# A change to a kernel

A Trainium2 kernel in Tile for eight cores. Each change is traced through the code before it is run; then its result is given, and at the end why.

## The inputs

From the reference program:

~~~python
D_MODEL = 1024
BATCH = 1
SEQ = 512
DEPTH = 1
CHUNK = 128
RET_HEADS = 4
RET_DK = 128
RET_DV = 256
RET_QK_W = RET_HEADS * RET_DK
RET_V_W = RET_HEADS * RET_DV
SGU_GROUPS = 4
SGU_W = 1024
SGU_GW = SGU_W // SGU_GROUPS
D_FF = 2816
CONV_W = 3
ROPE_BASE = 10000.0
EPS = 1e-6
IN_SPLITS = (RET_QK_W, RET_QK_W, RET_V_W, RET_V_W, SGU_W, SGU_W, D_MODEL, D_MODEL)
IN_W = sum(IN_SPLITS)
kernel_name = "hybrid_retention_sgu_convffn_block"
_drawn_inputs = setup_float32
def setup_float32(seed: int = 0) -> dict:
    key = jax.random.key(0)
    ks = jax.random.split(key, 20)
    f32 = jnp.float32
    nrm = lambda k, shape, s: jax.random.normal(k, shape, f32) * s
    gamma0 = 1.0 - 2.0 ** (-5.0 - np.arange(RET_HEADS, dtype=np.float32))
    logit0 = jnp.asarray(np.log(gamma0) - np.log1p(-gamma0), f32)
    return {
        "x": nrm(ks[0], (BATCH, SEQ, D_MODEL), 1.0),
        "g_pre_mix": 1.0 + nrm(ks[1], (D_MODEL,), 0.05),
        "w_in": nrm(ks[2], (D_MODEL, IN_W), D_MODEL ** -0.5),
        "ret_decay_logit": logit0[None, :] + nrm(ks[3], (2, RET_HEADS), 0.1),
        "sgu_ln_g": 1.0 + nrm(ks[4], (SGU_W,), 0.05),
        "sgu_ln_b": nrm(ks[5], (SGU_W,), 0.02),
        "w_spatial": nrm(ks[6], (SGU_GROUPS, CHUNK, CHUNK), CHUNK ** -0.5),
        "b_spatial": nrm(ks[7], (SGU_GROUPS, CHUNK), 0.02),
        "w_ret_o": nrm(ks[8], (RET_V_W, D_MODEL), RET_V_W ** -0.5),
        "w_sgu_o": nrm(ks[9], (SGU_W, D_MODEL), SGU_W ** -0.5),
        "w_out": nrm(ks[10], (D_MODEL, D_MODEL), D_MODEL ** -0.5),
        "g_post_mix": 1.0 + nrm(ks[11], (D_MODEL,), 0.05),
        "g_pre_ffn": 1.0 + nrm(ks[12], (D_MODEL,), 0.05),
        "w_up": nrm(ks[13], (D_MODEL, 2 * D_FF), D_MODEL ** -0.5),
        "conv_w": nrm(ks[14], (CONV_W, 2 * D_FF), CONV_W ** -0.5),
        "conv_b": nrm(ks[15], (2 * D_FF,), 0.02),
        "w_down": nrm(ks[16], (D_FF, D_MODEL), D_FF ** -0.5),
        "g_post_ffn": 1.0 + nrm(ks[17], (D_MODEL,), 0.05),
    }
def setup_float32(seed=0):
    import zlib
    import numpy as np
    out = dict(_drawn_inputs(seed))
    spreads = {}
    factors = {'sgu_ln_b': 4.193, 'b_spatial': 4.633, 'conv_b': 3.396}
    for name, (base, spread) in spreads.items():
        noise = np.random.default_rng([zlib.crc32(name.encode()), seed]).standard_normal(out[name].shape)
        drawn = base * np.exp(spread * noise) if base else spread * noise
        out[name] = __import__('jax').numpy.asarray(drawn.astype(out[name].dtype))
    for name, factor in factors.items():
        out[name] = (out[name] * factor).astype(out[name].dtype)
    return out
def setup_inputs():
    return {k: jnp.asarray(v).astype(jnp.bfloat16) for k, v in setup_float32(0).items()}
~~~

## The kernel

This version passes the check below.

~~~python
import math
import numpy as np
import ml_dtypes
import concourse.bass as bass
import concourse.tile as tile
from concourse.libnrt import PhysicalAddress, get_dma_mask_from_physical, logical_to_physical_core_id
from concourse import mybir
BF = mybir.dt.bfloat16
F32 = mybir.dt.float32
AF = mybir.ActivationFunctionType
OP = mybir.AluOpType
P = 128
S = 512
D = 1024
NCORE = 8
T = S // NCORE
FF = 2816
FFC = FF // NCORE
EPS = 1e-6
ALL8 = ("core_a", "core_b", "hbm")
PAIR = ("core_a", "core_b")
def input_shard_spec():
    return {
        "x": (None, ALL8, None),
        "ret_decay_logit": (None, PAIR),
        "sgu_ln_g": (ALL8,),
        "sgu_ln_b": (ALL8,),
        "w_sgu_o": (None, ALL8),
        "w_spatial": (PAIR, None, None),
        "b_spatial": (PAIR, None),
    }
def _rope_tables():
    half = 64
    inv = (1.0 / (10000.0 ** (np.arange(half, dtype=np.float32) / half))).astype(np.float32)
    ang = np.arange(S, dtype=np.float32)[None, :] * inv[:, None]
    cos, sin = np.cos(ang), np.sin(ang)
    return np.concatenate([cos, sin], 1).astype(ml_dtypes.bfloat16)
def kernel(tc: tile.TileContext, ins: dict, outs: list) -> None:
    nc = tc.nc
    out = outs[0]
    x = ins["x"]
    w_in = ins["w_in"]
    V, A, G, PE = nc.vector, nc.scalar, nc.gpsimd, nc.tensor
    rope_d = nc.inline_tensor(_rope_tables(), name="rope_const")
    pid = nc.partition_id(engines=[mybir.EngineType.SP])
    head = pid // 2
    with (
        tc.tile_pool(name="w", bufs=1) as wp,
        tc.tile_pool(name="wk", bufs=2) as wk,
        tc.tile_pool(name="ps", bufs=6, space=bass.MemoryType.PSUM) as pp,
        tc.tile_pool(name="pst", bufs=2, space=bass.MemoryType.PSUM) as pt,
    ):
        def after(load, dep):
            tc.add_manual_dep(load.ins, dep.ins.name, mybir.DependencyInfo(mybir.DependencyClass.Sync, mybir.DependencyReason.DATA), reason="load pacing")
        def psum(name):
            return pp.tile([P, 512], F32, name=name, tag="ps")
        KT = [(0, 128), (128, 128), (256, 96)]
        HALF = 4 * T
        def pair(name, shape_src, shape_dst, dt=BF):
            return wp.tile(shape_src, dt, name=name + "_src"), wp.tile(shape_dst, dt, name=name + "_dst")
        eh = [pair(f"eh{i}", [P, HALF], [P, 8, HALF]) for i in range(2)]
        e0 = pair("e0", [P, 8], [P, 8, 8], F32)
        e1z = pair("e1z", [P, S], [P, 8, S])
        e1a = pair("e1a", [P, 8, T], [P, 8, T])
        e1b = pair("e1b", [P, 8, 2 * T], [P, 8, 2 * T])
        e1g = pair("e1g", [P, 8, 2 * T], [P, 8, 2 * T])
        E3K = [(0, 2), (2, 4), (4, 8)]
        e3 = [pair(f"e3{i}", [P, (b - a) * T], [P, 8, (b - a) * T]) for i, (a, b) in enumerate(E3K)]
        e4 = [pair(f"e4{i}", [n, 8, T], [n, 8, T]) for i, (o, n) in enumerate(KT)]
        every = [*eh, e0, e1z, e1a, e1b, e1g, *e3, *e4]
        P5, NB = [(0, 16), (16, 32), (32, 64), (64, 96), (96, 128)], 3
        y5 = wp.tile([P, 512], BF, name="y5")
        e5 = wp.tile([P, NCORE, 512], BF, name="e5")
        ENG = mybir.EngineType
        with tc.collective(
            replica_groups=[list(range(8))],
            shared_outs=[*(d[:] for _, d in every), e5[:]],
            sems=len(every) + len(P5),
        ) as cc, tc.manual_schedule(engines={ENG.Activation, ENG.SP, ENG.DVE, ENG.PE, ENG.Pool}):
            slot = {id(p[1]): i for i, p in enumerate(every)}
            GATHER, SCATTER = dict(repeat="R p c -> S p R c"), dict(rearrange="R p S c -> S p R c")
            def exchange(p, how):
                sem = cc.sems[slot[id(p[1])]]
                inc = cc.remote_dma_broadcast_einops(p[1][:], p[0][:], remote_sem=sem, **how)
                trig = cc.last_trigger
                cc.wait_inc(sem, inc, acquire=[p[1][:]])
                return trig
            def to_rank0():
                for arm in tc.SwitchCoreId([ENG.Pool], n=256):
                    rank = arm.logical % NCORE
                    phys = logical_to_physical_core_id(arm.logical - rank, arm.node_id_4, trn_type="TRN2") % 128
                    to = PhysicalAddress.from_phys(phys)
                    mask = get_dma_mask_from_physical(arm.pa.phys, phys)
                    for i, (lo, hi) in enumerate(P5):
                        if i < NB:
                            continue
                        sem = cc.sems[len(every) + i]
                        cc.remote_dma(e5[lo:hi, rank, :], y5[lo:hi], remote_sem=sem, pid=to.pnc, routing_id=to.rid, dma_engine_mask=mask)
                        if rank == 0:
                            cc.wait_inc(sem, 4 * 16 + 4 * 8, acquire=[e5[lo:hi]])
                    for i, (lo, hi) in enumerate(P5[:NB]):
                        inc = cc.remote_dma_broadcast_einops(e5[lo:hi], y5[lo:hi], remote_sem=cc.sems[len(every) + i], **GATHER)
                        cc.wait_inc(cc.sems[len(every) + i], inc, acquire=[e5[lo:hi]])
            ones = wp.tile([P, P], BF, name="ones")
            V.memset(ones[:], 1.0)
            warm = wp.tile([P, S], BF, name="warm")
            V.memset(warm[:], 0.0)
            lnh_t = wp.tile([P, 1], F32, name="lnh_t")
            V.memset(lnh_t[:], math.log(0.5))
            eps_t = wp.tile([P, 1], F32, name="eps_t")
            V.memset(eps_t[:], EPS)
            one_t = wp.tile([P, 1], F32, name="one_t")
            V.memset(one_t[:], 1.0)
            identf = wp.tile([P, P], F32, name="identf")
            def warm_pe(n):
                pw = psum("pw")
                for _ in range(n):
                    PE.matmul(pw[:], ones[:], warm[:], start=True, stop=True)
            lgt = wp.tile([P, 2], BF, name="lgt")
            ident = wp.tile([P, P], BF, name="ident")
            rows = wp.tile([8, P], BF, name="rows")
            rows2 = wp.tile([24, P], BF, name="rows2")
            rope = wp.tile([P, 2 * S], BF, name="rope")
            wsp = wp.tile([P, P], BF, name="wsp")
            lnrow = wp.tile([2, P], BF, name="lnrow")
            bsp = wp.tile([P, P], BF, name="bsp")
            xown = wp.tile([T, D], BF, name="xown")
            cvrow = wp.tile([4, 2, FFC], BF, name="cvrow")
            dif = wp.tile([P, 896], F32, name="dif")
            nc.sync.dma_start(xown[:], x[0, :, :])
            V.memset(ident[:], 0.0)
            G.affine_select(out=ident[:], in_=ident[:], compare_op=OP.not_equal, fill=1.0, base=0, pattern=[[-1, P]], channel_multiplier=1)
            nc.scalar.dma_start(rows[:], ins["g_pre_mix"][:].rearrange("(k p) -> k p", p=P))
            A.preload_act_table_set("natural_log_exp_and_others")
            nc.scalar.dma_start(rope[0:64, :], rope_d[:, :])
            wbig = {n: wk.tile([P, 8, D], BF, name=n + "_sb", tag="W", bufs=3) for n in ("w_ret_o", "w_out")}
            wsgu = wp.tile([P, 8, P], BF, name="wsgu")
            wv = {n: ins[n].rearrange("(k p) n -> p k n", p=P) for n in wbig}
            G.dma_start(lgt[:], ins["ret_decay_logit"].rearrange("t o -> (t o)").partition_broadcast(P))
            G.iota(dif[:], [[1, 896]], base=-384, channel_multiplier=-1, allow_small_or_imprecise_dtypes=True)
            for i, n in enumerate(("g_post_mix", "g_pre_ffn", "g_post_ffn")):
                G.dma_start(rows2[i * 8:(i + 1) * 8, :], ins[n][:].rearrange("(k p) -> k p", p=P))
            loads = []
            KC = [(k, c) for k in range(8) for c in (0, 512)]
            def load_rows(n, gate=None, kcs=KC):
                for k, c in kcs:
                    load(wbig[n][:, k, c:c + 512], wv[n][:, k, c:c + 512], 6, gate=gate if (k, c) == kcs[0] else None)
            def load(o, i, ahead=3, gate=None):
                d = nc.sync.dma_start(o, i)
                if gate is not None:
                    after(d, gate)
                if len(loads) >= ahead:
                    after(d, loads[-ahead])
                loads.append(d)
                return d
            win_v = w_in.rearrange("(k p) n -> p k n", p=P)
            offs = [4096 + pid * P, 1024 + pid * P, 3072 + pid * P, 512 + head * P, head * P, 2048 + pid * P]
            wt = wp.tile([P, 8, 2 * P], BF, name="wt_svv")
            wb = [wp.tile([P, 8, P], BF, name=f"wb{b}") for b in range(2, 6)]
            for b in range(2):
                load(wt[:, :, b * P:(b + 1) * P], win_v[:, :, bass.ds(offs[b], P)], 4)
            on256 = wp.tile([P, P], BF, name="on256")
            V.memset(on256[:], 1.0 / 256)
            mh = wp.tile([P, 4], F32, name="mh")
            V.memset(mh[:], -0.5)
            def rstd(o, i, scale):
                A.activation(o, i, AF.Ln, bias=eps_t[:], scale=scale)
                A.activation(o, o, AF.Exp, scale=-0.5)
            warm_pe(3)
            gcol = wp.tile([P, 4, 8], F32, name="gcol")
            ssx = wp.tile([T, 2], F32, name="ssx")
            rsx = wp.tile([T, 1], F32, name="rsx")
            sqa = wk.tile([T, D], BF, name="sq", tag="big", bufs=6)
            pv = pt.tile([P, 8], BF, name="pv", tag="pt")
            PE.transpose(pv[:], rows[:], ident[0:8, 0:8])
            px = pt.tile([P, 8, T], BF, name="px", tag="pt")
            for k in range(8):
                PE.transpose(px[:, k, :], xown[:, k * P:(k + 1) * P], ident[0:T, 0:T])
            A.activation(sqa[:], xown[:], AF.Square, accum_out=ssx[:, 0:1])
            A.activation(rsx[:], ssx[:, 0:1], AF.Ln, bias=eps_t[0:T, :], scale=1.0 / D)
            A.activation(rsx[:], rsx[:], AF.Exp, scale=-0.5)
            V.tensor_copy(gcol[:, 0, :], pv[:])
            xpg = wp.tile([P, 8, T], F32, name="xpg")
            V.tensor_tensor(xpg[:], px[:], gcol[:, 0, :].unsqueeze(2).broadcast_to([P, 8, T]), OP.mult)
            drs = wp.tile([T, 2, T], BF, name="drs")
            V.tensor_scalar(drs[:, 0, :], ident[0:T, 0:T], rsx[:, 0:1], None, OP.mult)
            V.scalar_tensor_tensor(drs[:, 1, :], ident[0:T, 0:T], rsx[:, 0:1], drs[:, 0, :], OP.mult, OP.subtract)
            prs = psum("prs")
            for i in range(2):
                PE.matmul(prs[:, 0:T], ones[0:T, :], drs[:, i, :], start=(i == 0), stop=(i == 1))
            warm_pe(7)
            teh = []
            for h in range(2):
                V.tensor_tensor(eh[h][0][:].rearrange("p (k t) -> p k t", k=4), xpg[:, 4 * h:4 * h + 4, :], prs[:, 0:T].unsqueeze(1).broadcast_to([P, 4, T]), OP.mult)
                teh.append(exchange(eh[h], GATHER))
            dec = wp.tile([P, 896], F32, name="dec")
            lz = wp.tile([P, 2], F32, name="lz")
            la = wp.tile([P, 2], F32, name="la")
            lg = wp.tile([P, 2], F32, name="lg")
            nlgb = wp.tile([P, 1], F32, name="nlgb")
            dmid = wp.tile([P, 2, P], F32, name="dmid")
            V.tensor_scalar(lz[:], lgt[:], 0.0, None, OP.min)
            V.scalar_tensor_tensor(la[:], lz[:], 2.0, lgt[:], OP.mult, OP.subtract)
            A.activation(la[:], la[:], AF.Exp)
            A.activation(la[:], la[:], AF.Ln, bias=one_t[:], scale=1.0)
            G.dma_start(wsp[:], ins["w_spatial"][0, :, :])
            G.dma_start(lnrow[0:1, :], ins["sgu_ln_g"][:].unsqueeze(0))
            G.dma_start(lnrow[1:2, :], ins["sgu_ln_b"][:].unsqueeze(0))
            G.dma_start(bsp[:], ins["b_spatial"][0, :].partition_broadcast(P))
            def load_block(b, gate=None):
                for h in range(2):
                    load(wb[b - 2][:, 4 * h:4 * h + 4, :], win_v[:, 4 * h:4 * h + 4, bass.ds(offs[b], P)], 4, gate=gate)
            load_block(2, teh[0])
            load_block(3)
            load_block(4)
            load_block(5)
            wg = wp.tile([P, 8, 2 * P], BF, name="wgate")
            for h in range(2):
                load(wg[:, 4 * h:4 * h + 4, :], win_v[:, 4 * h:4 * h + 4, bass.ds(5120 + pid * 256, 256)], 4)
            wsgu_v = ins["w_sgu_o"].rearrange("(k p) n -> p k n", p=P)
            for h in range(2):
                load(wsgu[:, 4 * h:4 * h + 4, :], wsgu_v[:, 4 * h:4 * h + 4, :], 5)
            nc.sync.dma_start(cvrow[0:3, :, :], ins["conv_w"].rearrange("t (h n) -> t h n", h=2)[:, :, bass.ds(pid * FFC, FFC)])
            nc.sync.dma_start(cvrow[3:4, :, :], ins["conv_b"][:].unsqueeze(0).rearrange("t (h n) -> t h n", h=2)[:, :, bass.ds(pid * FFC, FFC)])
            load_rows("w_ret_o", None, KC[:14])
            V.tensor_tensor(lg[:], lz[:], la[:], OP.subtract)
            V.tensor_scalar(nlgb[:], lg[:, 1:2], -1.0, None, OP.mult)
            mid = slice(384, 512)
            V.tensor_scalar(dmid[:, 0, :], dif[:, mid], 0.0, nlgb[:, 0:1], OP.min, OP.mult)
            V.tensor_scalar(dmid[:, 1, :], dif[:, mid], 0.0, lg[:, 0:1], OP.max, OP.mult)
            V.tensor_tensor(dmid[:, 0, :], dmid[:, 0, :], dmid[:, 1, :], OP.add)
            A.activation(dec[:, 0:384], dif[:, 0:384], AF.Exp, scale=nlgb[:])
            A.activation(dec[:, 512:896], dif[:, 512:896], AF.Exp, scale=lg[:, 0:1])
            A.activation(dec[:, mid], dmid[:, 0, :], AF.Exp)
            A.preload_act_table_set("gelu_apprx_tanh_and_others")
            xoT = wp.tile([P, 8, T], F32, name="xoT")
            hv = [eh[h][1][:].rearrange("p r (k t) -> p k r t", k=4) for h in range(2)]
            hT = wp.tile([P, 8, S], BF, name="hT")
            for k in range(8):
                V.tensor_copy(hT[:, k, :].rearrange("p (r t) -> p r t", r=8), hv[k // 4][:, k % 4, :, :])
            def proj(w, o=0):
                ps = psum("pj")
                for k in range(8):
                    PE.matmul(ps[:], w[:, k, o:o + P], hv[k // 4][:, k % 4, :, :], start=(k == 0), stop=(k == 7))
                return ps
            gsv = wp.tile([P, 4, P], F32, name="gsv")
            vt = wp.tile([P, 4, P], BF, name="vt")
            pas = [psum(f"pa{i}") for i in range(4)]
            for h in range(2):
                for i in range(4):
                    for k in range(4):
                        PE.matmul(pas[i][:, 0:256], hT[:, 4 * h + k, i * P:(i + 1) * P], wt[:, 4 * h + k, :], start=(h == 0 and k == 0), stop=(h == 1 and k == 3))
            V.tensor_copy(xoT[:], px[:])
            V.tensor_copy(identf[:], ident[:])
            bt = lambda ap: ap.unsqueeze(1).broadcast_to([P, 8, T])
            gb = lambda i, n=T: gcol[:, i, :].unsqueeze(2).broadcast_to([P, 8, n])
            sqx = wp.tile([P, 8, T], BF, name="sqx")
            sx = wp.tile([P, T], F32, name="sx")
            xg1 = wp.tile([P, 8, T], F32, name="xg1")
            xog2 = wp.tile([P, 8, T], BF, name="xog2")
            g12 = wp.tile([P, 8], F32, name="g12")
            g11 = wp.tile([P, 8], F32, name="g11")
            g1m = wp.tile([P, 8, P], BF, name="g1m")
            def colsum(sq, w=None, ks=range(8)):
                pss = psum("cs")
                for i, k in enumerate(ks):
                    PE.matmul(pss[:, 0:T], ones[:] if w is None else w[:, k, :], sq[:, k, :], start=(i == 0), stop=(i == 7))
                return pss
            for i in range(4):
                A.activation(gsv[:, i, :], pas[i][:, 0:P], AF.Gelu_apprx_tanh, accum_out=e0[0][:, 2 * i:2 * i + 1])
            for i in range(4):
                sq2 = wk.tile([P, P], F32, name="sq2", tag="sq2")
                V.tensor_tensor_reduce(sq2[:], gsv[:, i, :], gsv[:, i, :], 1.0, 0.0, OP.mult, OP.add, accum_out=e0[0][:, 2 * i + 1:2 * i + 2])
            exchange(e0, GATHER)
            for i in range(4):
                V.tensor_copy(vt[:, i, :], pas[i][:, P:256])
            V.tensor_copy(rope[64:128, 0:S], rope[0:64, 0:S])
            V.tensor_scalar(rope[64:128, S:], rope[0:64, S:], -1.0, None, OP.mult)
            def raw(ps):
                t = wk.tile([P, S], BF, name="rraw", tag="half", bufs=6)
                A.activation(t[:], ps[:], AF.Copy)
                return t
            def rotary(raw, name):
                tmp = wk.tile([P, S], BF, name="rtmp", tag="half", bufs=6)
                r = wp.tile([P, S], BF, name=name)
                V.tensor_tensor(tmp[0:64, :], raw[64:128, :], rope[64:128, S:], OP.mult)
                V.tensor_tensor(tmp[64:128, :], raw[0:64, :], rope[0:64, S:], OP.mult)
                t2 = wk.tile([P, S], BF, name="rt2", tag="half", bufs=6)
                V.tensor_tensor(t2[:], raw[:], rope[:, 0:S], OP.mult)
                V.tensor_tensor(r[:], t2[:], tmp[:], OP.add)
                return r
            pu = proj(wb[0])
            uT = wp.tile([P, S], F32, name="uT")
            A.activation(uT[:], pu[:], AF.Gelu_apprx_tanh)
            pv = pt.tile([P, 24], BF, name="pv6", tag="pt")
            PE.transpose(pv[:], rows2[:], ident[0:24, 0:24])
            V.tensor_copy(gcol[:, 1:4, :], pv[:].rearrange("p (a k) -> p a k", a=3))
            lncol = wp.tile([P, 2], F32, name="lncol")
            wspT = wp.tile([P, P], BF, name="wspT")
            bmap = wp.tile([P, P], F32, name="bmap")
            pv = pp.tile([P, P], BF, name="pv4", tag="ps")
            PE.transpose(pv[:], wsp[:], ident[:])
            V.tensor_copy(wspT[:], pv[:])
            pv = pp.tile([P, 2], BF, name="pv2", tag="ps")
            PE.transpose(pv[:], lnrow[:], ident[0:2, 0:2])
            V.tensor_copy(lncol[:], pv[:])
            ssum = wp.tile([P, 8], F32, name="ssum")
            V.tensor_reduce(ssum[:], e0[1][:].rearrange("p r c -> p c r"), mybir.AxisListType.X, OP.add)
            V.tensor_scalar(ssum[:], ssum[:], 1.0 / D, None, OP.mult)
            sv3 = ssum[:].rearrange("p (i c) -> p i c", c=2)
            var = wp.tile([P, 4], F32, name="var")
            V.tensor_tensor(var[:], sv3[:, :, 0], sv3[:, :, 0], OP.mult)
            V.tensor_tensor(var[:], sv3[:, :, 1], var[:], OP.subtract)
            V.tensor_scalar(var[:], var[:], 0.0, EPS, OP.max, OP.add)
            rsv = wp.tile([P, 4], F32, name="rsv")
            G.tensor_tensor(g12[:], gcol[:, 1, :], gcol[:, 2, :], OP.mult)
            G.tensor_tensor(g11[:], gcol[:, 1, :], gcol[:, 1, :], OP.mult)
            G.tensor_tensor(rsv[:], var[:], mh[:], OP.pow)
            G.tensor_copy(g1m[:], g11[:].unsqueeze(2).broadcast_to([P, 8, P]))
            G.tensor_tensor(xog2[:], xoT[:], gb(2), OP.mult)
            A.activation(sqx[:], xoT[:], AF.Square)
            V.tensor_tensor(xg1[:], xoT[:], gb(1), OP.mult)
            svn = wp.tile([P, 4, P], BF, name="svn")
            for i in range(4):
                V.tensor_scalar(svn[:, i, :], gsv[:, i, :], ssum[:, 2 * i:2 * i + 1], rsv[:, i:i + 1], OP.subtract, OP.mult)
            rk = raw(proj(wb[1]))
            prw = psum("prw")
            PE.matmul(prw[:, 0:P], ones[:], wspT[:], start=True, stop=True)
            V.scalar_tensor_tensor(bmap[:], prw[:, 0:P], lncol[:, 1:2], bsp[:], OP.mult, OP.add)
            kT = rotary(rk, "kT")
            st = lambda ap: ap.rearrange("p (s t) -> p s t", s=8)
            rq = raw(proj(wb[2]))
            pm = psum("pm")
            for i in range(4):
                PE.matmul(pm[:, i * P:(i + 1) * P], svn[:, i, :], wspT[:], start=True, stop=True)
            mx = wk.tile([P, 4, P], F32, name="mx", tag="big", bufs=6)
            A.activation(mx[:].rearrange("p n c -> p (n c)"), pm[:], AF.Copy, scale=lncol[:, 0:1])
            G.tensor_tensor(mx[:], mx[:], bmap[:].unsqueeze(1).broadcast_to([P, 4, P]), OP.add)
            G.tensor_tensor(e1z[0][:], mx[:].rearrange("p n c -> p (n c)"), uT[:], OP.mult)
            exchange(e1z, GATHER)
            qT = rotary(rq, "qT")
            pT = wp.tile([P, 4, S], BF, name="pT")
            b3 = e1b[0][:].rearrange("p s (a t) -> p s a t", a=2)
            bg = e1g[0][:].rearrange("p s (a t) -> p s a t", a=2)
            st = lambda ap: ap.rearrange("p (s t) -> p s t", s=8)
            pg = proj(wb[3])
            th = wk.tile([P, S], F32, name="th", tag="big", bufs=6)
            A.activation(th[:], pg[:], AF.Tanh, scale=0.5)
            scores = []
            for j in range(4):
                ps = psum("psc")
                PE.matmul(ps[:], kT[:, j * P:(j + 1) * P], qT[:], start=True, stop=True)
                scores.append(ps)
            sc3 = wk.tile([P, S], F32, name="sc3", tag="big", bufs=6)
            A.activation(sc3[:], scores[3][:], AF.Copy, scale=128.0 ** -0.5)
            G.tensor_tensor(pT[:, 3, :], sc3[:], dec[:, 0:512], OP.mult)
            for j in range(3):
                V.scalar_tensor_tensor(pT[:, j, :], scores[j][:], 128.0 ** -0.5, dec[:, 384 - P * j:896 - P * j], OP.mult, OP.mult)
            def gate(f):
                pgt = proj(wg, f * P)
                thg = wk.tile([P, S], BF, name="thg", tag="half", bufs=6)
                A.activation(thg[:], pgt[:], AF.Tanh, scale=0.5)
                return thg
            thg = gate(0)
            V.scalar_tensor_tensor(b3[:, :, 1, :], st(th[:]), 1.0, st(pg[:]), OP.add, OP.mult)
            po = psum("po")
            for j in range(4):
                PE.matmul(po[:], vt[:, j, :], pT[:, j, :], start=(j == 0), stop=(j == 3))
            o_done = A.activation(b3[:, :, 0, :], st(po[:]), AF.Copy)
            exchange(e1b, SCATTER)
            load_rows("w_ret_o", o_done, KC[14:])
            load_rows("w_out")
            wup = []
            wup_v = ins["w_up"].rearrange("(k p) (h n) -> h p k n", p=P, h=2)
            for hh in range(2):
                t = wp.tile([P, 8, FFC], BF, name=f"wup{hh}")
                load(t[:], wup_v[hh][:, :, bass.ds(pid * FFC, FFC)], 6 if hh == 0 else 4)
                wup.append(t)
            V.tensor_scalar(bg[:, :, 0, :], st(thg[:]), 0.5, 0.5, OP.mult, OP.add)
            A.preload_act_table_set("natural_log_exp_and_others")
            pg1 = proj(wg, P)
            eg1 = wk.tile([P, S], F32, name="eg1", tag="big", bufs=6)
            A.activation(eg1[:], pg1[:], AF.Exp, scale=-1.0)
            hs = [slice(0, 4), slice(4, 8)]
            a3 = e1b[1][:].rearrange("p r (a t) -> p r a t", a=2)
            osq = wk.tile([P, 8, T], BF, name="osq", tag="half", bufs=6)
            V.tensor_tensor(osq[:], a3[:, :, 0, :], a3[:, :, 0, :], OP.mult)
            o4 = a3.rearrange("p (h j) a t -> p j h a t", j=2)
            q4 = osq[:].rearrange("p (h j) t -> p j h t", j=2)
            ys = psum("ys")
            for k in range(3):
                PE.matmul(ys[:], wsgu[:, k, :], e1z[1][:, k, :], start=(k == 0), stop=False)
            ps1, ps2 = psum("ps1"), psum("ps2")
            for j in range(2):
                PE.matmul(ps1[:, 0:256], on256[:], o4[:, j, :, 0, :], start=(j == 0), stop=(j == 1))
            for j in range(2):
                PE.matmul(ps2[:, 0:256], on256[:], q4[:, j, :, :], start=(j == 0), stop=(j == 1))
            for k in range(3, 8):
                PE.matmul(ys[:], wsgu[:, k, :], e1z[1][:, k, :], start=False, stop=(k == 7))
            psx = colsum(sqx)
            gates = e1g[1][:].rearrange("p r (a t) -> p (r a) t", a=2)
            k3 = lambda ap: ap.rearrange("p (k t) -> p k t", t=T)
            musq = wk.tile([P, 256], F32, name="musq", tag="half", bufs=6)
            A.activation(musq[:], ps1[:, 0:256], AF.Square)
            A.activation(eg1[:], eg1[:], AF.Ln, bias=one_t[:], scale=1.0)
            A.activation(bg[:, :, 1, :], st(eg1[:]), AF.Exp, scale=-1.0)
            exchange(e1g, SCATTER)
            va = wk.tile([P, 256], F32, name="va", tag="half", bufs=6)
            hb = lambda ap: ap.rearrange("p (h t) -> p h t", t=T).unsqueeze(2).broadcast_to([P, ap.shape[-1] // T, 2, T])
            h4 = lambda ap: ap.rearrange("p (h j) t -> p h j t", j=2)
            zc = wk.tile([P, 8, T], BF, name="zc", tag="half", bufs=6)
            o5 = a3.rearrange("p (h j) a t -> p h j a t", j=2)
            V.scalar_tensor_tensor(va[:], musq[:], -1.0, ps2[:, 0:256], OP.mult, OP.add)
            V.tensor_scalar(va[:], va[:], 0.0, EPS, OP.max, OP.add)
            A.activation(va[:], va[:], AF.Ln)
            A.activation(va[:], va[:], AF.Exp, bias=lnh_t[:], scale=-0.5)
            A.activation(e1a[0][:], st(ys[:]), AF.Copy)
            exchange(e1a, SCATTER)
            V.tensor_tensor(h4(zc[:]), o5[:, :, :, 0, :], hb(ps1[:, 0:256]), OP.subtract)
            V.tensor_tensor(zc[:], zc[:], a3[:, :, 1, :], OP.mult)
            zr = wk.tile([P, 8, T], BF, name="zr", tag="half", bufs=6)
            for i in range(2):
                V.tensor_tensor(h4(zr[:, hs[i], :]), h4(zc[:, hs[i], :]), hb(va[:, i * 128:(i + 1) * 128]), OP.mult)
            def fmm2(pss, w, rhs, cuts):
                for lo, hi in zip(cuts, cuts[1:]):
                    for f in range(8):
                        for k in range(lo, hi):
                            PE.matmul(pss[f // 4][:, (f % 4) * T:(f % 4 + 1) * T], w[:, k, f * P:(f + 1) * P], rhs[:, k, :], start=(k == 0 and f % 4 == 0), stop=(k == 7 and f % 4 == 3))
            yr = [psum("yra"), psum("yrb")]
            fmm2(yr, wbig["w_ret_o"], zr, (0, 4, 8))
            cvcol = wp.tile([P, 2, 3, 4], F32, name="cvcol")
            pv = pt.tile([P, 2, 3, 4], BF, name="pv3", tag="pt")
            for hh in range(2):
                for m, (o, n) in enumerate(KT):
                    PE.transpose(pv[0:n, hh, m, :], cvrow[:, hh, o:o + n], ident[0:4, 0:4])
            V.tensor_copy(sx[:], psx[:, 0:T])
            ms = wk.tile([P, 8, T], F32, name="ms", tag="ms", bufs=1)
            mr = wk.tile([P, 8, T], F32, name="mr", tag="big", bufs=6)
            mg = wk.tile([P, 8, T], BF, name="mg", tag="half", bufs=6)
            G.tensor_tensor(ms[:, hs[1], :], e1a[1][:, hs[1], :], gates[:, 12:16, :], OP.mult)
            for i in range(2):
                V.tensor_tensor(mr[:, hs[i], :], k3(yr[i][:, 0:256]), gates[:, hs[i], :], OP.mult)
                if i == 0:
                    V.tensor_tensor(ms[:, hs[0], :], e1a[1][:, hs[0], :], gates[:, 8:12, :], OP.mult)
                V.tensor_tensor(mg[:, hs[i], :], mr[:, hs[i], :], ms[:, hs[i], :], OP.add)
            to = [psum("toa"), psum("tob")]
            fmm2(to, wbig["w_out"], mg, (0, 4, 6, 7, 8))
            b4 = lambda ap: ap.unsqueeze(1).broadcast_to([P, 4, T])
            gs = lambda ap: ap.unsqueeze(2).broadcast_to([P, 4, T])
            sqt = wk.tile([P, 8, T], BF, name="sqt", tag="half", bufs=6)
            xtg = wk.tile([P, 8, T], BF, name="xtg", tag="half", bufs=6)
            tgg = wk.tile([P, 8, T], BF, name="tgg", tag="half", bufs=6)
            for i in range(2):
                A.activation(sqt[:, hs[i], :], k3(to[i][:, 0:256]), AF.Square)
                V.tensor_tensor(xtg[:, hs[i], :], k3(to[i][:, 0:256]), xg1[:, hs[i], :], OP.mult)
            s1 = colsum(sqt)
            s3 = colsum(sqt, g1m)
            s2 = colsum(xtg)
            warm_pe(16)
            r1 = wk.tile([P, T], F32, name="r1", tag="rr", bufs=4)
            r1b = wk.tile([P, T], BF, name="r1b", tag="rrb")
            rr1 = wk.tile([P, T], F32, name="rr1", tag="rr", bufs=4)
            A.activation(rr1[:], s1[:, 0:T], AF.Ln, bias=eps_t[:], scale=1.0 / D)
            A.activation(r1[:], rr1[:], AF.Exp, scale=-0.5)
            A.activation(rr1[:], rr1[:], AF.Exp, scale=-1.0)
            A.activation(r1b[:], r1[:], AF.Copy)
            for i in range(2):
                V.tensor_tensor(tgg[:, hs[i], :], k3(to[i][:, 0:256]), gs(g12[:, hs[i]]), OP.mult)
            q1 = wk.tile([P, T], F32, name="q1", tag="rr", bufs=4)
            q2 = wk.tile([P, T], F32, name="q2", tag="rr2", bufs=1)
            V.scalar_tensor_tensor(q1[:], s2[:, 0:T], 2.0, r1[:], OP.mult, OP.mult)
            V.tensor_tensor(q2[:], rr1[:], s3[:, 0:T], OP.mult)
            V.tensor_tensor(q1[:], q1[:], sx[:], OP.add)
            V.tensor_tensor(q1[:], q1[:], q2[:], OP.add)
            r2 = wk.tile([P, T], F32, name="r2", tag="rr", bufs=4)
            rstd(r2[:], q1[:], 1.0 / D)
            A.preload_act_table_set("gelu_apprx_tanh_and_others")
            for i, E in ((1, G), (0, V)):
                E.tensor_tensor(tgg[:, hs[i], :], tgg[:, hs[i], :], b4(r1b[:]), OP.mult)
                E.tensor_tensor(tgg[:, hs[i], :], tgg[:, hs[i], :], xog2[:, hs[i], :], OP.add)
            te3 = []
            for i, (a, b) in enumerate(E3K):
                V.tensor_tensor(e3[i][0][:].rearrange("p (k t) -> p k t", t=T), tgg[:, a:b, :], r2[:].unsqueeze(1).broadcast_to([P, b - a, T]), OP.mult)
                te3.append(exchange(e3[i], GATHER))
            x2 = wk.tile([P, 4, 2, T], F32, name="x2", tag="big", bufs=6)
            for b in range(2):
                V.tensor_tensor(x2[:, :, b, :], k3(to[b][:, 0:256]), gs(gcol[:, 1, hs[b]]), OP.mult)
            V.tensor_tensor(x2[:].rearrange("p c b t -> p (c b) t"), x2[:].rearrange("p c b t -> p (c b) t"), bt(r1[:]), OP.mult)
            for b in range(2):
                V.tensor_tensor(x2[:, :, b, :], x2[:, :, b, :], xoT[:, hs[b], :], OP.add)
            V.tensor_copy(cvcol[:, :, 0:2, :], pv[:, :, 0:2, :])
            V.tensor_copy(cvcol[0:96, :, 2, :], pv[0:96, :, 2, :])
            wdn_v = ins["w_down"].rearrange("(r q) n -> q r n", r=8)
            wdn = []
            for m, (o, n) in enumerate(KT):
                t = wk.tile([P, 8, D], BF, name=f"wdn{m}", tag="W", bufs=3)
                for r in range(8 if m < 2 else 5):
                    for c in range(2 if m == 0 and r < 2 else 1):
                        cs = slice(c * 512, c * 512 + 512) if m == 0 and r < 2 else slice(0, D)
                        load(t[0:n, r, cs], wdn_v[o:o + n, r, cs], ahead=5 if (m == 0 and r < 2) or m == 2 else 4, gate=te3[0] if m == 0 and 1 <= r < 5 and (r, c) != (1, 0) else None)
                wdn.append(t)
            h2 = [e[1][:].rearrange("p r (k t) -> p k r t", t=T) for e in e3]
            for m, (o, n) in enumerate(KT):
                ps2 = [psum("pup") for _ in range(2)]
                order = [(hh, i) for i in range(3) for hh in range(2)] if m == 0 else [(hh, i) for hh in range(2) for i in range(3)]
                for hh, i in order:
                    a, b = E3K[i]
                    for k in range(a, b):
                        PE.matmul(ps2[hh][0:n, :], wup[hh][:, k, o:o + n], h2[i][:, k - a, :, :], start=(k == 0), stop=(k == 7))
                if m == 0:
                    px2 = psum("px2")
                    for c in range(4):
                        PE.transpose(px2[:, c * P:(c + 1) * P], x2[:, c, :, :].rearrange("p b t -> p (b t)"), identf[:])
                    x2T = wp.tile([P, 512], F32, name="x2T")
                cs = [wk.tile([P, S], F32, name="cvt", tag="big", bufs=6) for _ in range(2)]
                ga = wk.tile([P, S], F32, name="ga", tag="big", bufs=6) if m < 2 else wk.tile([P, S], BF, name="gab", tag="half", bufs=6)
                cw = lambda hh, j: cvcol[0:n, hh, m, j:j + 1]
                for hh in range(2):
                    A.activation(cs[hh][0:n, :], ps2[hh][0:n, :], AF.Identity, bias=cw(hh, 3), scale=cw(hh, 1))
                if m == 0:
                    A.activation(x2T[:], px2[:], AF.Copy)
                for hh in range(2):
                    c, ps = cs[hh], ps2[hh]
                    V.scalar_tensor_tensor(c[0:n, 1:S], ps[0:n, 0:S - 1], cw(hh, 0), c[0:n, 1:S], OP.mult, OP.add)
                    o = c
                    if (m, hh) == (2, 1):
                        o = cs[1] = wk.tile([P, S], BF, name="cvb", tag="half", bufs=6)
                        G.tensor_copy(o[0:n, S - 1:S], c[0:n, S - 1:S])
                    V.scalar_tensor_tensor(o[0:n, 0:S - 1], ps[0:n, 1:S], cw(hh, 2), c[0:n, 0:S - 1], OP.mult, OP.add)
                A.activation(ga[0:n, :], cs[0][0:n, :], AF.Gelu_apprx_tanh)
                hid = (G if m < 2 else V).tensor_tensor(e4[m][0][:], st(ga[0:n, :]), st(cs[1][0:n, :]), OP.mult)
                exchange(e4[m], SCATTER)
            tab = A.preload_act_table_set("natural_log_exp_and_others")
            for r, lo, hi in ((5, 0, D), (6, 0, D), (7, 0, 512), (7, 512, D)):
                load(wdn[2][0:96, r, lo:hi], wdn_v[256:352, r, lo:hi], ahead=5, gate=tab)
            pd = [psum("pda"), psum("pdb")]
            for m, (o, n) in enumerate(KT):
                seq = [(r, f) for r in range(8) for f in range(8)]
                if m == 2:
                    seq = [x for x in seq if x[0] < 7] + [(7, f) for f in range(8)]
                for r, f in seq:
                    PE.matmul(pd[f // 4][:, (f % 4) * T:(f % 4 + 1) * T], wdn[m][0:n, r, f * P:(f + 1) * P], e4[m][1][:, r, :], start=(m == 0 and r == 0 and f % 4 == 0), stop=(m == 2 and r == 7 and f % 4 == 3))
            sqc = wk.tile([P, 8, T], BF, name="sqc", tag="half", bufs=6)
            tg2 = wk.tile([P, 4, 2, T], BF, name="tg2", tag="tg2")
            ptg = pt.tile([P, 4, P], BF, name="ptg", tag="pt")
            for b in range(2):
                sq_ = lambda: A.activation(sqc[:, hs[b], :], k3(pd[b][:, 0:256]), AF.Square)
                tg_ = lambda lo=0, hi=4: V.tensor_tensor(tg2[:, lo:hi, b, :], k3(pd[b][:, lo * T:hi * T]), gcol[:, 3, 4 * b + lo:4 * b + hi].unsqueeze(2).broadcast_to([P, hi - lo, T]), OP.mult)
                sq_()
                if b == 0:
                    tg_()
                else:
                    tg_(0, 2)
                    tg_(2, 4)
            s4 = psum("s4")
            for kh in range(2):
                for b in range(2):
                    for k in range(4 * kh, 4 * kh + 4):
                        PE.matmul(s4[b * T:(b + 1) * T, 0:1], sqc[:, k, :], ones[:, 0:1], start=(k == 0), stop=(k == 7))
            for c in range(4):
                PE.transpose(ptg[:, c, :], tg2[:, c, :, :].rearrange("p b t -> p (b t)"), ident[:])
            r3 = wk.tile([P, 1], F32, name="r3", tag="r3")
            rstd(r3[:], s4[:, 0:1], 1.0 / D)
            V.scalar_tensor_tensor(y5[:], ptg[:].rearrange("p c f -> p (c f)"), r3[:, 0:1], x2T[:], OP.mult, OP.add)
            to_rank0()
        with tc.If(pid == 0):
            ov = out[0, :, :].rearrange("(r t) (b n) -> b t r n", r=8, b=2)
            for i, eng in ((0, nc.sync), (1, nc.sync), (3, nc.sync), (4, nc.sync), (2, nc.sync)):
                lo, hi = P5[i]
                eng.dma_start(ov[lo // T, lo % T:lo % T + hi - lo], e5[lo:hi])
~~~

## The check

Each version is built for the chip and then run in the instruction-level simulator with its race detector on. The run must end, and the outputs must be finite and agree with the reference within bounds. A version can fail by a data race, a semaphore race, a deadlock, NaN or inf, wrong values, a read of memory that it has not written, or a refusal by the build. The simulator fills memory that was never written with NaN and refuses most reads of bytes that still belong to an earlier tile. Tile gives a tile its slot at its first write; tiles of one tag take their slots in the order in which the code first writes them, while other ready work may be reordered; a deadlock over slots is found when the kernel is built.

## Change 1, to the kernel above

~~~diff
--- before.py
+++ after.py
@@ -123,7 +123,7 @@
             rope = wp.tile([P, 2 * S], BF, name="rope")
             wsp = wp.tile([P, P], BF, name="wsp")
             lnrow = wp.tile([2, P], BF, name="lnrow")
-            bsp = wp.tile([P, P], BF, name="bsp")
+            bsp = wp.tile([1, P], BF, name="bsp")
             xown = wp.tile([T, D], BF, name="xown")
             cvrow = wp.tile([4, 2, FFC], BF, name="cvrow")
             dif = wp.tile([P, 896], F32, name="dif")
@@ -140,6 +140,7 @@
             G.iota(dif[:], [[1, 896]], base=-384, channel_multiplier=-1, allow_small_or_imprecise_dtypes=True)
             for i, n in enumerate(("g_post_mix", "g_pre_ffn", "g_post_ffn")):
                 G.dma_start(rows2[i * 8:(i + 1) * 8, :], ins[n][:].rearrange("(k p) -> k p", p=P))
+            G.dma_start(wsp[:], ins["w_spatial"][0, :, :])
             loads = []
             KC = [(k, c) for k in range(8) for c in (0, 512)]
             def load_rows(n, gate=None, kcs=KC):
@@ -203,10 +204,9 @@
             V.scalar_tensor_tensor(la[:], lz[:], 2.0, lgt[:], OP.mult, OP.subtract)
             A.activation(la[:], la[:], AF.Exp)
             A.activation(la[:], la[:], AF.Ln, bias=one_t[:], scale=1.0)
-            G.dma_start(wsp[:], ins["w_spatial"][0, :, :])
             G.dma_start(lnrow[0:1, :], ins["sgu_ln_g"][:].unsqueeze(0))
             G.dma_start(lnrow[1:2, :], ins["sgu_ln_b"][:].unsqueeze(0))
-            G.dma_start(bsp[:], ins["b_spatial"][0, :].partition_broadcast(P))
+            G.dma_start(bsp[:], ins["b_spatial"][0, :].unsqueeze(0))
             def load_block(b, gate=None):
                 for h in range(2):
                     load(wb[b - 2][:, 4 * h:4 * h + 4, :], win_v[:, 4 * h:4 * h + 4, bass.ds(offs[b], P)], 4, gate=gate)
@@ -326,7 +326,11 @@
             rk = raw(proj(wb[1]))
             prw = psum("prw")
             PE.matmul(prw[:, 0:P], ones[:], wspT[:], start=True, stop=True)
-            V.scalar_tensor_tensor(bmap[:], prw[:, 0:P], lncol[:, 1:2], bsp[:], OP.mult, OP.add)
+            pbs = psum("pbs")
+            PE.matmul(pbs[:, 0:P], ones[0:1, :], bsp[:], start=True, stop=True)
+            bspb = wp.tile([P, P], BF, name="bspb")
+            V.tensor_copy(bspb[:], pbs[:, 0:P])
+            V.scalar_tensor_tensor(bmap[:], prw[:, 0:P], lncol[:, 1:2], bspb[:], OP.mult, OP.add)
             kT = rotary(rk, "kT")
             st = lambda ap: ap.rearrange("p (s t) -> p s t", s=8)
             rq = raw(proj(wb[2]))
@@ -413,9 +417,9 @@
             V.scalar_tensor_tensor(va[:], musq[:], -1.0, ps2[:, 0:256], OP.mult, OP.add)
             V.tensor_scalar(va[:], va[:], 0.0, EPS, OP.max, OP.add)
             A.activation(va[:], va[:], AF.Ln)
-            A.activation(va[:], va[:], AF.Exp, bias=lnh_t[:], scale=-0.5)
             A.activation(e1a[0][:], st(ys[:]), AF.Copy)
             exchange(e1a, SCATTER)
+            A.activation(va[:], va[:], AF.Exp, bias=lnh_t[:], scale=-0.5)
             V.tensor_tensor(h4(zc[:]), o5[:, :, :, 0, :], hb(ps1[:, 0:256]), OP.subtract)
             V.tensor_tensor(zc[:], zc[:], a3[:, :, 1, :], OP.mult)
             zr = wk.tile([P, 8, T], BF, name="zr", tag="half", bufs=6)
@@ -427,7 +431,11 @@
                         for k in range(lo, hi):
                             PE.matmul(pss[f // 4][:, (f % 4) * T:(f % 4 + 1) * T], w[:, k, f * P:(f + 1) * P], rhs[:, k, :], start=(k == 0 and f % 4 == 0), stop=(k == 7 and f % 4 == 3))
             yr = [psum("yra"), psum("yrb")]
-            fmm2(yr, wbig["w_ret_o"], zr, (0, 4, 8))
+            for b in range(2):
+                for lo in (0, 4):
+                    for f in range(4):
+                        for k in range(lo, lo + 4):
+                            PE.matmul(yr[b][:, f * T:(f + 1) * T], wbig["w_ret_o"][:, k, (4 * b + f) * P:(4 * b + f + 1) * P], zr[:, k, :], start=(k == 0 and f == 0), stop=(k == 7 and f == 3))
             cvcol = wp.tile([P, 2, 3, 4], F32, name="cvcol")
             pv = pt.tile([P, 2, 3, 4], BF, name="pv3", tag="pt")
             for hh in range(2):
@@ -494,9 +502,10 @@
             wdn = []
             for m, (o, n) in enumerate(KT):
                 t = wk.tile([P, 8, D], BF, name=f"wdn{m}", tag="W", bufs=3)
-                for r in range(8 if m < 2 else 5):
-                    for c in range(2 if m == 0 and r < 2 else 1):
-                        cs = slice(c * 512, c * 512 + 512) if m == 0 and r < 2 else slice(0, D)
+                for r in range(8 if m < 2 else 6):
+                    fine = (m == 0 and r < 2) or (m == 2 and r == 5)
+                    for c in range(1 if m == 2 and r == 5 else 2 if fine else 1):
+                        cs = slice(c * 512, c * 512 + 512) if fine else slice(0, D)
                         load(t[0:n, r, cs], wdn_v[o:o + n, r, cs], ahead=5 if (m == 0 and r < 2) or m == 2 else 4, gate=te3[0] if m == 0 and 1 <= r < 5 and (r, c) != (1, 0) else None)
                 wdn.append(t)
             h2 = [e[1][:].rearrange("p r (k t) -> p k r t", t=T) for e in e3]
@@ -531,7 +540,7 @@
                 hid = (G if m < 2 else V).tensor_tensor(e4[m][0][:], st(ga[0:n, :]), st(cs[1][0:n, :]), OP.mult)
                 exchange(e4[m], SCATTER)
             tab = A.preload_act_table_set("natural_log_exp_and_others")
-            for r, lo, hi in ((5, 0, D), (6, 0, D), (7, 0, 512), (7, 512, D)):
+            for r, lo, hi in ((5, 512, D), (6, 0, D), (7, 0, 512), (7, 512, D)):
                 load(wdn[2][0:96, r, lo:hi], wdn_v[256:352, r, lo:hi], ahead=5, gate=tab)
             pd = [psum("pda"), psum("pdb")]
             for m, (o, n) in enumerate(KT):
~~~

### Trace

1. Hunks in the diff's order.
 - `bsp` shrinks from [128,128] to [1,128] bf16.
 - The `wsp` load moves up the GpSimd queue, ahead of the projection loads.
 - The `bsp` load becomes a one-row DMA.
 - A new PSUM tile `pbs` (tag `ps`, 6 slots) is written by a K=1 matmul. A new SBUF tile `bspb` [128,128] bf16 holds its copy, and `bmap` reads `bspb`.
 - The Exp on `va` moves behind the `e1a` copy and exchange.
 - The `fmm2(yr, ...)` call becomes an explicit loop, bank by bank.
 - The `wdn` loads gain (m=2, r=5, columns 0:512), and the tail entry for r=5 narrows to 512:1024.

2. `bsp` shapes. The DMA source `ins["b_spatial"][0, :].unsqueeze(0)` is [1,128], equal to the tile. Is any partition other than 0 still read? The only remaining reader is `PE.matmul(pbs[:, 0:P], ones[0:1, :], bsp[:], ...)`. The stationary operand is [1,128], the moving operand [1,128], and the output [128,128]. Both operands start at partition 0, with K=1. Each output is 1.0 × b[c], so all 128 rows hold the same vector that the broadcast DMA used to give.

3. Precision and legality of the broadcast. The product of bf16 values lands in fp32 PSUM, and `V.tensor_copy(bspb[:], pbs[:, 0:P])` rounds back to the same bf16 value, so nothing is lost. `bmap` then takes `prw` from PSUM with `lncol` and `bspb` from SBUF. The Trainium skill allows a VectorE instruction at most one tensor input from PSUM; reading `pbs` directly beside `prw` would break that, and the copy avoids it.

4. `wsp` moved earlier. Its tile is allocated above the new line, its source is an input, and nothing else writes it. The single reader is `PE.transpose(pv[:], wsp[:], ident[:])`, far later, with a Tile dependency on the DMA. The old line is deleted, so there is one write only. `lnrow` keeps its two loads in place.

5. Can `pbs` deadlock the `ps` slots? Numbering the first writes: pw 1, prs 2, pw 3, pas 4–7, pu 8, pv4 9, pv2 10, rk 11, prw 12, pbs 13, rq 14, pm 15, pg 16, psc 17–20, gate(0) 21, po 22. With six slots, if they are taken in turn:
 - pbs needs pas3, last read by the `vt` copies, earlier in Vector order.
 - rq needs pu (the Gelu into `uT`); pm needs pv4 and pg needs pv2, both read by Vector before `ssum`.
 - psc0 needs rk (read by `raw`), psc1 needs prw (the `bmap` op), psc2 needs pbs (the `bspb` copy), psc3 needs rq.
 - gate(0) needs pm, read by the ACT copy into `mx`.
 - In turn, po would need pg, last read by the `b3[:, :, 1, :]` op, which Vector issues before anything that needs po.
 
 From 17 on, what is waited for sits earlier in its engine's order. The peak is pg, four scores and the gate tile: six, which fits. Tiles from 23 on keep their earlier distances.

6. Does Vector wait on something behind itself at the new copy? Vector needs pbs; PE reaches it after prw, whose input `wspT` was copied earlier on Vector. The `bsp` DMA is issued on GpSimd before the exchanges, and `lnrow` beside it is already needed by an earlier PE transpose. No cycle forms.

7. SBUF space. Adding the declared tiles per partition: `wp` comes to about 134,992 bytes before the change, and `wk` about 74,248 (W 49,152, big 12,288, half 6,144, sq2 1,024, ms 2,048, rr group about 1,536, tg2 2,048, r3 8). That is 209,240. `bspb` adds 256; `bsp` saves nothing, since a one-row tile still reserves its bytes on all partitions. The result is 209,496 against about 208 KiB, leaving about 3,300. Rounding small tiles up to 32 bytes costs a few hundred bytes, so it fits.

8. The Exp moved. ACT order is now Ln(va), Copy ys→e1a, exchange, Exp(va). Who reads `va` in between? The two `zc` ops on Vector do not. The first reader is the `zr` product, traced after the Exp, so it sees the exponentiated value. Could ACT stall ahead of the Exp? The copy needs only the `ys` matmuls, issued earlier, and these need `e1z`. Even if the `e1a` arrival wait held ACT, every core's send precedes its own Exp, so no core's arrival depends on it.

9. `yr` loop. For b=0: lo=0, f=0, k=0 sets start and clears that bank's bits; f=1..3 at k=0 lack start, and the Trainium skill says a matmul overwrites where the bit is clear. Middle trip lo=4, f=0, k=4 accumulates. The last trip, lo=4, f=3, k=7, sets stop. For b=1 the weight columns are (4+f)·128 and its first matmul clears only bank yrb. All eight k terms occur once per output, in the same order per column as before.

10. An overlap follows: yrb is written while Vector may read yra. They are separate tiles, hence separate banks, and the `mr` read of yra depends on yra's last matmul. `zr` halves are tracked by region, and both come before this loop on Vector.

11. `wdn` ranges. m=0: r=0,1 give two halves, r=2..7 full rows. m=1: eight full rows. m=2: r=0..4 full; r=5 has `fine` true but `range(1)`, so only 0:512. The tail adds (5,512:1024), (6, full), (7, both halves). Every byte read by the down matmuls on partitions 0:96 is written once.

12. Is the early r=5 half legal in its slot? The W order is w_ret_o, w_out, wdn0, wdn1, wdn2 over three slots; wdn2 takes w_out's slot, whose last readers are the `to` matmuls. Its r=0 load already has that release wait. `ahead=5` and `gate=None` refer to loads issued earlier, so pacing cannot point forward. The half and its tail partner touch disjoint columns.

13. Forecast: no fault follows from any hunk. The riskiest new access is the `bspb` read in `bmap`, closed by `V.tensor_copy(bspb[:], pbs[:, 0:P])` just above it. The added PSUM slot closes by the count in step 5, and the regrouped accumulation by `start=(k == 0 and f == 0)` per bank. The version should pass.

Verdict before the run: it passes the check (chance of passing: 93 in 100).

### Result

The version passed the check.

## Why change 1 passed

A near version was refused by the build:

~~~text
AssertionError: scalar_tensor_tensor: in0 and in1 cannot both be in PSUM; an instruction reads at most one non-scalar input from PSUM (copy one to SBUF first)
~~~

From that version to this one:

~~~diff
--- before.py
+++ after.py
@@ -329,5 +329,7 @@
             pbs = psum("pbs")
             PE.matmul(pbs[:, 0:P], ones[0:1, :], bsp[:], start=True, stop=True)
-            V.scalar_tensor_tensor(bmap[:], prw[:, 0:P], lncol[:, 1:2], pbs[:, 0:P], OP.mult, OP.add)
+            bspb = wp.tile([P, P], BF, name="bspb")
+            V.tensor_copy(bspb[:], pbs[:, 0:P])
+            V.scalar_tensor_tensor(bmap[:], prw[:, 0:P], lncol[:, 1:2], bspb[:], OP.mult, OP.add)
             kT = rotary(rk, "kT")
             st = lambda ap: ap.rearrange("p (s t) -> p s t", s=8)
~~~

The place most likely to break is the new sum behind `bmap`. `prw` is already in PSUM, and the change now builds the bias broadcast there too: `bsp` is one row, and `PE.matmul(pbs[:, 0:P], ones[0:1, :], bsp[:], ...)` spreads it over 128 partitions.

The line that keeps it right is `V.tensor_copy(bspb[:], pbs[:, 0:P])`. `scalar_tensor_tensor` then has one PSUM tensor, `prw`, and one SBUF tensor, `bspb`; `lncol[:, 1:2]` is a pointer scalar and does not count.

The near version passed `pbs[:, 0:P]` as in1 beside `prw[:, 0:P]`, and the build refused exactly that: "in0 and in1 cannot both be in PSUM". The message states the rule, and the Trainium skill's page on PSUM agrees: a VectorE instruction takes at most one tensor input from PSUM. By that page, trn2 given two reads the second as zeros without an error, so the bias would drop out of `bmap` (not run).

Before the change the broadcast DMA filled `bsp` in SBUF, so the limit was not touched.

The copy costs no precision: with K=1 each product is 1.0 times a bf16 value, so rounding back to bf16 restores it. Its 256 bytes bring the declared total to 209,496 of about 208 KiB.

The trace in hindsight. The forecast was right. Step 3 decided it: it named the limit of one PSUM tensor input and the copy that respects it, which is what the near version's message confirms.

Step 6 is false in "The `bsp` DMA is issued on GpSimd before the exchanges": the two `eh` exchanges are written before it; it stands before the `e0` exchange and later ones. Its conclusion holds.

The numbering 1 to 22 in step 5 and the sums 134,992, 74,248 and 209,496 in step 7 recount correctly. The pass settles the doubts about slots and space at build, and about the split `wdn` row and regrouped `yr` sums in the simulator.

To carry over. When a broadcast operand of a two-tensor VectorE instruction moves from a DMA into SBUF to a matmul into PSUM, check whether the other tensor input is already in PSUM and whether one of them is copied to SBUF first.
